# A change to a kernel

A Trainium2 kernel in raw Bass. Each change is traced through the code before it is run; then its result is given, and at the end why.

## The inputs

From the reference program:

~~~python
D_MODEL = 1024
BATCH = 1
SEQ = 256
DEPTH = 2
N_MIXERS = 2
N_SSM_LAYERS = (DEPTH + 1) // 2
N_ATT_LAYERS = DEPTH // 2
SSM_WIDTH = D_MODEL // 2
SSM_CH = 16
SSM_GROUPS = SSM_WIDTH // SSM_CH
SSM_STATE = 64
DT_MIN, DT_MAX = 1e-3, 1e-1
HEAD_DIM = 64
N_HEADS = D_MODEL // HEAD_DIM
N_KV_HEADS = N_HEADS // 4
KV_GROUP = N_HEADS // N_KV_HEADS
IDX_HEADS = max(4, D_MODEL // 128)
IDX_DIM = 64
TOPK_MAX = 256
Q_BLOCK = 128
ROPE_THETA = 10000.0
ATT_SPLITS = (N_HEADS * HEAD_DIM, N_KV_HEADS * HEAD_DIM, N_KV_HEADS * HEAD_DIM,
              IDX_HEADS * IDX_DIM, IDX_DIM, IDX_HEADS)
ATT_IN_COLS = sum(ATT_SPLITS)
D_FF = 4 * D_MODEL
NORM_EPS = 1e-6
DEPTH_2 = 1
SSD_EXPAND = 2
D_INNER = SSD_EXPAND * D_MODEL
SSD_HEAD_DIM = 64
SSD_HEADS = D_INNER // SSD_HEAD_DIM
SSD_GROUPS = 8
D_STATE = 128
SSD_CONV = 4
SSD_CHUNK = 128
SSD_CONV_DIM = D_INNER + 2 * SSD_GROUPS * D_STATE
SSD_NORM_GROUP = D_INNER // SSD_GROUPS
ATTN_WINDOWS = (128, 512, 2048)
ATTN_BLOCK = 128
def setup_inputs(seed=0):
    out = dict(first_inputs(seed))
    for name, value in second_inputs(seed + 1).items():
        if name != "x":
            out[name + "_2"] = value
    return out
def setup_inputs(seed=0):
    import zlib
    import numpy as np
    out = dict(_drawn_inputs(seed))
    spreads = {}
    factors = {'ssm_lam_re': 49.958,
     'norm1_g_2': 2.832,
     'ssd_conv_b_2': 8.0,
     'd_skip_2': 21.654,
     'ssd_norm_g_2': 4.318,
     'q_norm_g_2': 8.0,
     'k_norm_g_2': 8.0,
     'norm2_g_2': 3.214,
     'ffn_conv_b_2': 8.0}
    for name, (base, spread) in spreads.items():
        noise = np.random.default_rng([zlib.crc32(name.encode()), seed]).standard_normal(out[name].shape)
        drawn = base * np.exp(spread * noise) if base else spread * noise
        out[name] = __import__('jax').numpy.asarray(drawn.astype(out[name].dtype))
    for name, factor in factors.items():
        out[name] = (out[name] * factor).astype(out[name].dtype)
    return out
~~~

## The kernel

This version passes the check below. Parts that the changes do not touch are left out, as marked.

~~~python
import concourse.bass as bass
from concourse import mybir
from contextlib import ExitStack
import numpy as np
F32 = mybir.dt.float32
F32R = mybir.dt.float32r
BF16 = mybir.dt.bfloat16
I32 = mybir.dt.int32
ALU = mybir.AluOpType
ACT = mybir.ActivationFunctionType
AXIS = mybir.AxisListType
P = 128
SEQ = 256
TB = SEQ // P
D = 1024
KD = D // P
EPS = 1e-6
# ... lines 18 to 24 left out
NH, NKV, HD, IH, TOPK = 16, 4, 64, 8, 64
# ... lines 26 to 36 left out
AW = 3 * 8 * 64
# ... lines 38 to 42 left out
C_ID, C_UU, C_GT, C_NEGT, C_CAUS, C_DIL, C_COS, C_SIN, C_SEL, C_PAR = (
# ... lines 44 to 46 left out
R_CB, R_FB, R_SN, R_QG, R_KG = 0, 32, 76, 92, 93
# ... lines 48 to 50 left out
JOBS2 = [(2 * pr + hh, tb) for pr in range(4) for tb in range(TB) for hh in range(2)]
G_WX, G_WB, G_WC, G_BX, G_BB, G_BC, G_NG, G_D, G_DT, G_A, G_NB, G_END = 0, 8, 12, 16, 18, 19, 20, 22, 24, 32, 40, 52
N_S5, N_LATE = 9, 12
P_ATT, P_B2, P_SSD, P_WOUT2 = 37, 82, 111, 143
# ... lines 55 to 71 left out
    def link(self, ins):
        ins.then_inc(self.sem, 1)
        self.n += 1
        self.eng.wait_ge(self.sem, self.off + self.n)
# ... lines 76 to 81 left out
def build(nc, ins, out):
    ctx = ExitStack()
    with ctx:
# ... lines 85 to 87 left out
        def S(name):
            if name not in sems:
                sems[name] = ctx.enter_context(nc.semaphore(name))
            return sems[name]
        raw = sb("raw", [P, 2, 2, 1024])
        HI = sb("HI", [P, 4, 2048], F32R)
        LO = sb("LO", [P, 4, 2048], F32R)
        XH = sb("XH", [P, KD, SEQ], F32R)
        XL = sb("XL", [P, KD, SEQ], F32R)
        HH = sb("HH", [P, 2, 2, SEQ], F32R)
        HL = sb("HL", [P, 2, 2, SEQ], F32R)
        OH = HH[:, :, :, :].rearrange("p a b t -> p (a b) t")
        OL = HL[:, :, :, :].rearrange("p a b t -> p (a b) t")
# ... lines 101 to 108 left out
        gpost = sb("gpost", [P, D])
        gpre = sb("gpre", [P, D])
        half = sb("half", [P, 24])
# ... lines 112 to 120 left out
        acc = ctx.enter_context(nc.psum_tensor("acc", [P, TB, D], F32))
        wk = ctx.enter_context(nc.psum_tensor("wk", [P, 4, 512], F32))
        accf = acc[:, :, :].rearrange("p a n -> p (a n)")
        def carve(at, *shape):
            n = int(np.prod(shape))
            v = arena[:, at:at + n]
            if len(shape) == 2:
                return v.rearrange("p (a b) -> p a b", a=shape[0])
            if len(shape) == 3:
                return v.rearrange("p (a b c) -> p a b c", a=shape[0], b=shape[1])
            return v
        ident = cst[:, C_ID:C_ID + P]
# ... lines 133 to 135 left out
        def pcol(block, r):
            return cols[:, block, r:r + 1]
# ... lines 138 to 175 left out
        left = carve(10128, TB, SEQ)
        keep = carve(10640, TB, SEQ)
        p1 = carve(11152, 3, 512)
        pT1 = carve(12688, 2, 512)
        qk2 = carve(0, TB, AW)
# ... lines 181 to 197 stand in the diff
        xconv = carve(2568, 2, SEQ)
        xtanh = carve(3080, 2, SEQ)
        xsc = carve(3592, 2, 2, SEQ)
        bcpad = carve(4616, 2, 260)
        bconv = carve(5136, 2, SEQ)
# ... lines 203 to 218 left out
        yf = y[:, :, :].rearrange("p b n -> p (b n)")
# ... lines 220 to 232 left out
        def _(sp):
            ring = Ring()
            def load(a, b, shape):
# ... lines 236 to 238 left out
                for part, src in zip("ab", (a, b)):
                    if not first:
                        sp.wait_ge(S(f"lo_{part}"), piece - 1)
                    dst = raw[:, s % 2, "ab".index(part), 0:rows_k * n]
                    sp.dma_start(dst.rearrange("p (k n) -> p k n", n=n), src).then_inc(S(f"loaded_{part}{s % 2}"), 16)
# ... lines 244 to 321 left out
        SMALL = {P_ATT + 8: 8 * ATT_TAIL, P_B2: 8 * SH}
# ... lines 323 to 327 left out
        def low_part(eng, tensor_tensor, ring, part, n):
            s, _, piece = ring.next()
            m = n // 2
            cs = slice(0, m) if part == "a" else slice(m, n)
            eng.wait_ge(S(f"hi_{part}"), piece + 1)
            tensor_tensor(LO[:, s, cs], raw[:, s % 2, "ab".index(part), 0:m], HI[:, s, cs].bitcast(F32),
                          ALU.subtract).then_inc(S(f"lo_{part}"), 1)
        def turn_table(eng, link, i0, i1, at):
            e = e_tab[:, i0:i1]
            eng.tensor_copy(e[:, :, 0, 1:2], sm5[:, 5, i0:i1].unsqueeze(2))
            link(eng.tensor_copy(e[:, :, 1, 1:2], sm5[:, 4, i0:i1].unsqueeze(2)))
            L = 1
            while L < SEQ:
                n = min(L, SEQ - 1 - L)
                er, ei = e[:, :, 0, 1:1 + n], e[:, :, 1, 1:1 + n]
                ur = e[:, :, 0, L:L + 1].to_broadcast([P, i1 - i0, n])
                ui = e[:, :, 1, L:L + 1].to_broadcast([P, i1 - i0, n])
# ... lines 345 to 349 left out
                link(eng.tensor_tensor(nr, nr, tmp, ALU.subtract))
# ... lines 351 to 354 left out
        def _(pool):
            ring = Ring()
            steps = Steps(pool, S("pool_step"))
            G = nc.gpsimd
            nc.gpsimd.memset(ones[:, :], 1.0).then_inc(S("ones_set"), 1)
            steps.link(G.memset(half[:, :], -0.5))
            def row_rstd(e):
                for tb in range(TB):
                    cs = slice(tb, tb + 1)
# ... lines 364 to 373 stand in the diff
            def loop(turns, per, first):
                with pool.Fori(0, turns) as i:
                    ring.enter(i, per)
                    for j in range(4 * per):
# ... lines 378 to 380 left out
            upto(1)
            pool.wait_ge(S("sin5_ready"), 1)
            turn_table(G, steps.link, E_SPLIT, ST, 1536)
            upto(3)
            for i in range(ST):
                b = i % 2
                pool.wait_ge(S("bu_read"), i + 1)
                G.tensor_tensor(rotB[:, b, 0, :], rotB[:, b, 1, :], rotB[:, b, 0, :], ALU.subtract)\
# ... lines 389 to 392 left out
                G.tensor_tensor(prod_im[:, b, 0, :], zz[:, b, 0, :], e_tab[:, i, 1, :], ALU.mult)
                G.tensor_tensor(prod_im[:, b, 1, :], zz[:, b, 1, :], e_tab[:, i, 0, :], ALU.mult)\
                    .then_inc(S("xi5_ready"), 1)
            upto(6)
            row_rstd(1)
            row_rstd(2)
            upto(8)
            upto(5)
            loop(7, 1, 9)
            upto(P_ATT + 1)
            row_rstd(3)
            row_rstd(4)
            upto(P_ATT + 14)
            row_rstd(5)
            row_rstd(6)
            upto(P_ATT + 16)
            loop(7, 1, P_ATT + 17)
# ... lines 410 to 419 stand in the diff
                steps.enter(i, 0)
                for j in range(8):
                    low_part(pool, G.tensor_tensor, ring, "b", 2048)
            ring.leave(3)
            upto(P_WOUT2 + 5)
            row_rstd(9)
            upto(P_WOUT2 + 8)
            loop(9, 1, P_WOUT2 + 9)
            upto(P_WOUT2 + 4 + 43)
        @block.tensor
        def _(pe):
            ring = Ring()
            mm = nc.tensor.matmul
            def arrived():
                s, _, piece = ring.next()
                pe.wait_ge(S("lo_a"), piece + 1)
                pe.wait_ge(S("lo_b"), piece + 1)
                return s
            def used(ins):
                ins.then_inc(S("piece_done"), 1)
            def three(o, lh, ll, rh, rl, start, stop, skip=False):
                mm(o, lh, rh, start=start, stop=False, skip_group_check=skip)
                mm(o, lh, rl, start=False, stop=False, skip_group_check=skip)
                return mm(o, ll, rh, start=False, stop=stop, skip_group_check=skip)
            def ch_major(s, bank, paired=False):
                for j in range(2):
                    for k in range(KD):
                        w = (j * KD + k) * P if paired else k * 256 + j * P
                        last = three(wk[:, bank, j * SEQ:(j + 1) * SEQ], HI[:, s, w:w + P], LO[:, s, w:w + P],
                                     XH[:, k, :], XL[:, k, :], k == 0, k == KD - 1)
                return last
            def tok_major(s, outs, k0, kt, n, start, stop, xh=XH, xl=XL, skip=False):
                for tb in range(TB):
                    for k in range(kt):
                        ts = slice(tb * P, (tb + 1) * P)
                        last = three(outs(tb), xh[:, k0 + k, ts], xl[:, k0 + k, ts], HI[:, s, k * n:(k + 1) * n],
                                     LO[:, s, k * n:(k + 1) * n], start and k == 0, stop and k == kt - 1, skip)
                return last
            def clear_acc():
                for q in range(4):
                    mm(accf[:, q * 512:(q + 1) * 512], zero_bf[:, 0:P], zero_bf[:, :], start=True, stop=False,
                       skip_group_check=True)
            def down(s, tiles, last_group, kt=2):
                for tb in range(TB):
                    ts = slice(tb * P, (tb + 1) * P)
                    for kk in range(kt):
                        xh, xl = tiles(kk)
                        stop = last_group and kk == kt - 1
                        for lhs, w, end in ((xh, HI, False), (xh, LO, False), (xl, HI, stop)):
# ... lines 469 to 611 left out
            for job, (tb, h0, nh) in enumerate(IJOBS):
                if job >= 4:
                    pe.wait_ge(S("rel_read"), job - 3)
                K = P * (tb + 1)
                for b in range(nh):
                    hd = h0 + 2 * b
# ... lines 618 to 621 left out
            def scores1(n):
                tb, h0, nh = JOBS1[n]
                K = P * (tb + 1)
# ... lines 625 to 628 left out
                for b in range(nh):
                    hd = h0 + 2 * b
                    hs = slice(64 * (hd % 2), 64 * (hd % 2) + 64)
                    last = mm(wk[:, n % 4, b * K:(b + 1) * K], qT1[hs, hd // 2, tb * P:(tb + 1) * P],
                              kT1[hs, hd // 4, 0:K], start=True, stop=True)
                last.then_inc(S("s1_psum"), 1)
            def weighted1(n):
# ... lines 636 to 639 left out
                for b in range(4):
                    last = nc.tensor.transpose(accf[:, (n % 2) * 512 + b * P:(n % 2) * 512 + (b + 1) * P],
                                               p1[:, n % 3, b * P:(b + 1) * P], ident)
# ... lines 643 to 646 left out
                for b in range(nh):
                    hd = h0 + 2 * b
                    o = 1024 + (n % 2) * 512 + b * P
                    for kb in range(tb + 1):
                        last = mm(accf[64 * (hd % 2):64 * (hd % 2) + 64, o:o + P],
                                  pj[:, kb, VOFF + (hd // 4) * 64:VOFF + (hd // 4) * 64 + 64],
                                  pT1[:, n % 2, (b * (tb + 1) + kb) * P:(b * (tb + 1) + kb + 1) * P],
                                  start=(kb == 0), stop=(kb == tb))
# ... lines 655 to 663 left out
            for p in range(4):
                s = arrived()
                used(down(s, lambda kk: (XH[:, 2 * p + kk, :], XL[:, 2 * p + kk, :]), p == 3))
            mlp(1)
            norm_transpose(4)
# ... lines 669 to 706 stand in the diff
                if n >= 2:
                    pe.wait_ge(S("s2_read"), n - 1)
                hs = slice(64 * (hd % 2), 64 * (hd % 2) + 64)
                for gi in range(3):
                    o = (n % 2) * 1024 + gi * K
# ... lines 712 to 750 stand in the diff
            for p in range(2):
                s = arrived()
                used(down(s, lambda kk: (OH[:, 2 * p + kk, :], OL[:, 2 * p + kk, :]), p == 1))
            pe.wait_ge(S("merged_attn"), 1)
            clear_acc()
            def ssd_step(g, par, proj, ssd, fin, first=False):
                gpv = gp[:, 1 - par, :]
                def decay_rows(m):
                    b = m % 2
                    if m >= 2:
                        pe.wait_ge(S("L_read"), g * 4 - 4 + m - 1)
                    elif not first:
                        if m == 0:
                            pe.wait_ge(S("bc_read"), g)
                        elif not (isinstance(g, int) and g < 2):
                            pe.wait_ge(S("y_read"), g - 1)
                    a0 = gpv[:, G_A + m:G_A + m + 1].to_broadcast([P, P])
                    a1 = gpv[:, G_A + 4 + m:G_A + 5 + m].to_broadcast([P, P])
                    mm(wk[:, b, 0:P], id_bf[:, :], neg_bf[:, :], start=True, stop=False, skip_group_check=True)
                    mm(wk[:, b, 2 * P:3 * P], id_bf[:, :], neg_bf[:, :], start=False, stop=False, skip_group_check=True)
# ... lines 771 to 785 stand in the diff
                    for j in range(2):
                        last = mm(wk[:, 3, 0:SEQ], ones[:, :], sq2[:, j, :], start=(j == 0), stop=(j == 1))
                    last.then_inc(S("gn_psum"), 1)
                if ssd:
                    pe.wait_ge(S("xsc_ready"), g)
                    if fin:
                        pe.wait_ge(S("gn_read"), g - 1)
                    for j in range(2):
                        for tb in range(TB):
                            o = tb * 256 + j * P
                            last = nc.tensor.transpose(wk[:, 3, o:o + P], xsc[:, 1 - par, j, tb * P:(tb + 1) * P], ident)
                    last.then_inc(S("X_psum"), 1)
                    decay_rows(2)
                    decay_rows(3)
                if proj:
                    pe.wait_ge(S("z_read"), g + 1)
                    s = arrived()
                    used(ch_major(s, 2))
                if fin:
                    pe.wait_ge(S("Y_lo"), g - 1)
                    s = arrived()
                    end = isinstance(g, int) and g == 9
                    used(down(s, lambda kk: (HH[:, par, kk, :], HL[:, par, kk, :]), end))
                if ssd:
# ... lines 810 to 812 left out
                    mm(wk[:, 3, 0:SEQ], bc[:, 0, 0:P], bc[:, 1, :], start=True, stop=True)
                    mm(wk[:, 3, SEQ:SEQ + P], bc[:, 0, P:SEQ], bc[:, 1, P:SEQ], start=True, stop=True)\
                        .then_inc(S("CB_psum"), 1)
                if proj:
                    if ssd:
                        pe.wait_ge(S("L_read"), g * 4 - 1)
                    s = arrived()
                    used(ch_major(s, 0, True))
                if ssd:
                    for m in range(4):
# ... lines 823 to 825 left out
                        ps = slice(64 * (m % 2), 64 * (m % 2) + 64)
                        o = (m // 2) * SEQ
                        mm(wk[ps, 1, o:o + SEQ], Xt[:, 0, m * 64:(m + 1) * 64], Lm[:, m, 0:SEQ],
                           start=True, stop=False, skip_group_check=True)
                        last = mm(wk[ps, 1, o + P:o + SEQ], Xt[:, 1, m * 64:(m + 1) * 64], Lm[:, m, SEQ:SEQ + P],
# ... lines 831 to 881 left out
        def _(act):
# ... lines 883 to 894 left out
            with nc.allow_non_contiguous_dma(reason="two vectors of 32"):
                for dst, src in s5_loads(ins, rows, pair, braw, craw):
                    nc.scalar.dma_start(dst, src).then_inc(S("s5_in"), 16)
                nc.scalar.dma_start(cst[:, P:], ins["consts"][:, P:]).then_inc(S("consts_in"), 16)
                for dst, src in late_loads(ins, rows, alog, dtb):
                    nc.scalar.dma_start(dst, src).then_inc(S("late_in"), 16)
# ... lines 901 to 904 left out
            def hi_next():
# ... lines 906 to 909 left out
                for j, part in enumerate("ab"):
                    act.wait_ge(S(f"loaded_{part}{s % 2}"), k * 32 + (16 * (s // 2) + 16))
                    A(HI[:, s, j * m:(j + 1) * m], raw[:, s % 2, j, 0:m], ACT.Copy).then_inc(S(f"hi_{part}"), 1)
            def hi_to(n):
                while ring.n <= n:
                    hi_next()
            def done(n):
                act.wait_ge(S("piece_done"), n + 1)
            def squares(src, tb, sem, count):
                act.wait_ge(S(sem), count)
                A(y[:, tb, :], src[:, tb, :], ACT.Square, accum_out=ssq[:, tb:tb + 1]).then_inc(S("ssq_ready"), 1)
# ... lines 921 to 926 left out
            def xT_high(n):
                for q in range(4):
                    tb, b = q // 2, q % 2
                    act.wait_ge(S("xT_psum"), 4 * n + q + 1)
                    A(XH[:, 4 * b:4 * b + 4, tb * P:(tb + 1) * P], wk[:, q, :].rearrange("p (k t) -> p k t", k=4),
                      ACT.Copy).then_inc(S("xT_hi"), 1)
# ... lines 933 to 942 left out
            A(pairb[:, :], accf[:, P:P + 32], ACT.Copy).then_inc(S("cols_ready"), 1)
# ... lines 944 to 971 left out
            for q in range(4):
                act.wait_ge(S("yv_ready"), q + 1)
                steps.link(A(zf[:, q, :], yv[:, q, :], ACT.Gelu_apprx_tanh))
                A(XH[:, q, :], zf[:, q, :], ACT.Copy).then_inc(S("z_hi"), 1)
# ... lines 976 to 1020 left out
            for c in range(5):
# ... lines 1022 to 1025 left out
                for tb in range(TB):
                    b = 2 * (c % 2) + tb
                    last = A(pj[:, tb, c * 512:c * 512 + w], wk[:, b, 0:w], ACT.Copy)
                last.then_inc(S("pj_read"), 1)
            hi_to(P_ATT + 12)
            for n in range(10):
                tb, job = n // 5, n % 5
                act.wait_ge(S("qkT_psum"), n + 1)
                dst = [qT1[:, 0:4], qT1[:, 4:8], kT1, qiT, None][job]
                ts = slice(tb * P, (tb + 1) * P)
                if job == 4:
                    last = A(kiT[:, ts], wk[:, n % 4, 0:P], ACT.Copy)
                else:
                    last = A(dst[:, :, ts], wk[:, n % 4, :].rearrange("p (b t) -> p b t", b=4), ACT.Copy)
# ... lines 1040 to 1045 left out
            def exps1(n):
                tb, h0, nh = JOBS1[n]
                K = P * (tb + 1)
                act.wait_ge(S("m1_ready"), n + 1)
                for b in range(nh):
                    s = p1[:, n % 3, b * K:(b + 1) * K]
                    last = A(s, s, ACT.Exp, bias=small[:, n % 2, 1, b:b + 1], scale=HD ** -0.5,
                             accum_out=small[:, n % 2, 2, b:b + 1])
                last.then_inc(S("e1_ready"), 1)
            def copies1(n):
# ... lines 1056 to 1059 left out
                A(pT1[:, n % 2, :], accf[:, (n % 2) * 512:(n % 2 + 1) * 512], ACT.Copy).then_inc(S("pT1_ready"), 1)
                act.wait_ge(S("o1_psum"), n + 1)
                o = 1024 + (n % 2) * 512
                hs = slice(64 * (h0 % 2), 64 * (h0 % 2) + 64)
                A(XH[hs, h0 // 2:h0 // 2 + nh, tb * P:(tb + 1) * P],
                  accf[hs, o:o + nh * P].rearrange("p (a t) -> p a t", t=P), ACT.Copy).then_inc(S("o1_hi"), 1)
            exps1(0)
            for n in range(len(JOBS1)):
                if n + 1 < len(JOBS1):
                    exps1(n + 1)
                copies1(n)
            hi_to(P_ATT + 14)
            post(3, P_ATT + 12)
# ... lines 1073 to 1083 stand in the diff
                      scale=gcol).then_inc(S("qkT2_read"), 1)
            hi_to(P_B2 + 3)
            act.wait_ge(S("sp_arg"), 1)
            A(sp2[:, :, :], sp2[:, :, :], ACT.Exp).then_inc(S("sp_exp"), 1)
            for c in range(9):
# ... lines 1089 to 1102 stand in the diff
                         accf[:, 1024 + n * 32:1024 + (n + 1) * 32].rearrange("p (g m) -> p g m", g=SG),
# ... lines 1104 to 1138 stand in the diff
            def ssd_step(g, par, piece, proj, ssd, fin, splits, first=False):
                gpv = gp[:, 1 - par, :]
                def decays(m):
                    act.wait_ge(S("L_psum"), g * 4 - 4 + m + 1)
                    if not (isinstance(g, int) and g < 2):
                        act.wait_ge(S("y_psum"), g - 1)
                    for blk, c in ((0, 0), (1, 8), (2, 4)):
                        last = A(Lm[:, m, blk * P:(blk + 1) * P], wk[:, m % 2, blk * P:(blk + 1) * P], ACT.Exp,
                                 bias=gpv[:, G_NB + c + m:G_NB + c + m + 1])
# ... lines 1148 to 1157 stand in the diff
                        act.wait_ge(S("yz_ready"), g - 1)
                    A(zc[:, par, :, :], wk[:, 2, :].rearrange("p (j t) -> p j t", j=2), ACT.Copy, scale=0.5)\
# ... lines 1160 to 1165 stand in the diff
                if splits >= 3:
                    hi_next()
                if fin:
                    act.wait_ge(S("yn_ready"), g - 1)
                    A(HH[:, par, :, :], yn[:, :, :], ACT.Copy).then_inc(S("Y_hi"), 1)
                if proj:
# ... lines 1172 to 1174 left out
                    A(xpad[:, :, 3:3 + SEQ], wk[:, 2, :].rearrange("p (j t) -> p j t", j=2), ACT.Copy)\
# ... lines 1176 to 1178 left out
                if proj:
# ... lines 1180 to 1186 left out
                    A(bcpad[:, :, 3:3 + SEQ], wk[:, 0, :].rearrange("p (j t) -> p j t", j=2), ACT.Copy)\
# ... lines 1188 to 1195 left out
                if ssd:
# ... lines 1197 to 1199 left out
                    A(sq2[:, :, :], yz[:, 1 - par, :, :], ACT.Square).then_inc(S("sq_ready"), 1)
# ... lines 1201 to 1209 left out
            hi_to(P_WOUT2 + 2)
            for b in range(4):
                act.wait_ge(S("mT_psum"), b + 1)
                A(XH[:, 2 * b:2 * b + 2, :], wk[:, b, :].rearrange("p (k t) -> p k t", k=2), ACT.Copy)\
# ... lines 1214 to 1229 left out
            def ffn_hi(c, par):
                act.wait_ge(S("fh_ready"), c + 1)
                A(HH[:, par, 0, :], fhid[:, par, :], ACT.Copy).then_inc(S("f_hi"), 1)
# ... lines 1233 to 1252 left out
        def _(dve):
# ... lines 1254 to 1256 left out
            V = nc.vector
            TT, TS, STT = V.tensor_tensor, V.tensor_scalar, V.scalar_tensor_tensor
            def lo_next():
                low_part(dve, TT, ring, "a", size(ring.n))
            def lo_to(n):
                while ring.n <= n:
                    lo_next()
            def done(n):
                dve.wait_ge(S("piece_done"), n + 1)
            def rsqrt(v, t, r):
                link(TS(r.bitcast(I32), v.bitcast(I32), -0.5, 1597463007.0, ALU.mult, ALU.add))
                for _ in range(3):
                    link(STT(t, r, -0.5, r, ALU.mult, ALU.mult))
                    link(TT(t, t, v, ALU.mult))
                    link(STT(r, t, 1.5, r, ALU.add, ALU.mult))
# ... lines 1272 to 1277 left out
            def xT_low(n):
                for q in range(4):
                    tb, b = q // 2, q % 2
                    dve.wait_ge(S("xT_hi"), 4 * n + q + 1)
                    ks, ts = slice(4 * b, 4 * b + 4), slice(tb * P, (tb + 1) * P)
                    TT(XL[:, ks, ts], wk[:, q, :].rearrange("p (k t) -> p k t", k=4), XH[:, ks, ts].bitcast(F32),
                       ALU.subtract).then_inc(S("xT_lo"), 1)
# ... lines 1285 to 1319 left out
            TS(v5[6], v5[6], -1.0, float(np.pi / 2), ALU.mult, ALU.add).then_inc(S("ang5_ready"), 1)
# ... lines 1321 to 1381 left out
            def z_low(q):
                dve.wait_ge(S("z_hi"), q + 1)
                TT(XL[:, q, :], zf[:, q, :], XH[:, q, :].bitcast(F32), ALU.subtract).then_inc(S("z_lo"), 1)
# ... lines 1385 to 1425 left out
            def mlp(layer, first):
# ... lines 1427 to 1429 left out
                def hidden(c, par):
# ... lines 1431 to 1433 left out
                    TT(HL[:, par, :, :], sq_b[:, par, :].rearrange("p (j t) -> p j t", j=2),
                       HH[:, par, :, :].bitcast(F32), ALU.subtract).then_inc(S("hid_lo"), 1)
# ... lines 1436 to 1479 left out
            for tb in range(TB):
                K = P * (tb + 1)
                sc, lf, kp = score[:, tb, 0:K], left[:, tb, 0:K], keep[:, tb, 0:K]
                for job, (jtb, h0, nh) in enumerate(IJOBS):
# ... lines 1484 to 1486 left out
                    for b in range(nh):
                        hd = h0 + 2 * b
# ... lines 1489 to 1503 left out
            def masked1(n):
                tb, h0, nh = JOBS1[n]
                K = P * (tb + 1)
# ... lines 1507 to 1510 left out
                TT(s, wk[:, n % 4, :].rearrange("p (a k) -> p a k", a=nh),
                   keep[:, tb, 0:K].unsqueeze(1).to_broadcast([P, nh, K]), ALU.add).then_inc(S("s1_read"), 1)
# ... lines 1513 to 1516 left out
            def normed1(n):
                tb, h0, nh = JOBS1[n]
                K = P * (tb + 1)
# ... lines 1520 to 1524 left out
            def o1_low(n):
# ... lines 1526 to 1528 left out
                ts = slice(tb * P, (tb + 1) * P)
                hs = slice(64 * (h0 % 2), 64 * (h0 % 2) + 64)
                TT(XL[hs, h0 // 2:h0 // 2 + nh, ts], accf[hs, o:o + nh * P].rearrange("p (a t) -> p a t", t=P),
                   XH[hs, h0 // 2:h0 // 2 + nh, ts].bitcast(F32), ALU.subtract).then_inc(S("o1_lo"), 1)
# ... lines 1533 to 1541 left out
            lo_to(P_ATT + 14)
# ... lines 1543 to 1546 left out
            lo_to(P_B2 + 3)
            done(P_B2)
# ... lines 1549 to 1553 left out
            TS(sp1[:, :, :], sp1[:, :, :], 0.0, None, ALU.max).then_inc(S("sp_arg"), 1)
            dve.wait_ge(S("sp_exp"), 1)
            link(TS(sp3[:, :, :], sp2[:, :, :], 2.0, None, ALU.add))
            link(V.reciprocal(sp3[:, :, :], sp3[:, :, :]))
            link(TT(sp2[:, :, :], sp2[:, :, :], sp3[:, :, :], ALU.mult))
            link(TT(sp3[:, :, :], sp2[:, :, :], sp2[:, :, :], ALU.mult))
            link(TS(dt_tok[:, :, :], sp3[:, :, :], 2.0 / 17, 2.0 / 15, ALU.mult, ALU.add))
            for n in (13, 11, 9, 7, 5, 3, 1):
                link(TT(dt_tok[:, :, :], dt_tok[:, :, :], sp3[:, :, :], ALU.mult))
                link(TS(dt_tok[:, :, :], dt_tok[:, :, :], 2.0 / n, None, ALU.add))
# ... lines 1564 to 1567 left out
                last = STT(a_tok[:, tb, :], dt_tok[:, tb, :], -1.0, alog[:, :], ALU.mult, ALU.mult)
            last.then_inc(S("a_ready"), 1)
            dve.wait_ge(S("a_ready"), 1)
            for tb in range(TB):
                for at, t in ((G_DT, dt_tok), (G_A, a_tok)):
# ... lines 1573 to 1601 stand in the diff
                dve.wait_ge(S("s2_read"), n + 1)
                link(V.tensor_reduce(small[:, n % 2, 0, 0:1], s, AXIS.X, ALU.max))
                TS(small[:, n % 2, 1, 0:1], small[:, n % 2, 0, 0:1], -HD ** -0.5, None, ALU.mult)\
                    .then_inc(S("m2_ready"), 1)
            def normed2(n):
# ... lines 1607 to 1630 stand in the diff
            link(TS(g_ssd[:, :, :], g_ssd[:, :, :], 0.5, 0.5, ALU.mult, ALU.add))
            done(P_SSD - 1)
            for tb in range(TB):
                last = TT(y[:, tb, :], y[:, tb, :], acc[:, tb, :], ALU.mult)
            V.memset(xpad[:, :, 0:3], 0.0)
            V.memset(bcpad[:, :, 0:3], 0.0).then_inc(S("merged_attn"), 1)
            dve.wait_ge(S("merged_attn"), 1)
            lo_to(P_SSD + 2)
            def conv4(dst, src, w, b):
                link(TS(dst, src[:, 0:SEQ], w[0], b, ALU.mult, ALU.add))
                for k in (1, 2):
                    link(STT(dst, src[:, k:k + SEQ], w[k], dst, ALU.mult, ALU.add))
                return STT(dst, src[:, 3:3 + SEQ], w[3], dst, ALU.mult, ALU.add)
            def ssd_step(g, par, proj, ssd, fin, splits, first=False):
# ... lines 1645 to 1649 left out
                if fin:
                    dve.wait_ge(S("gn_psum"), g - 1)
                    TS(gv_[:, :], wk[:, 3, 0:SEQ], 1.0 / 256, EPS, ALU.mult, ALU.add).then_inc(S("gn_read"), 1)
                    dve.wait_ge(S("gn_read"), g - 1)
                    rsqrt(gv_[:, :], gt_[:, :], gr_[:, :])
# ... lines 1655 to 1658 left out
                if proj:
                    gi = g if isinstance(g, int) else g
                    V.tensor_copy(gpn, gpall[:, bass.ds(gi, 1), :].rearrange("p a n -> p (a n)"))\
                        .then_inc(S("gp_ready"), 1)
                    dve.wait_ge(S("gp_ready"), g + 1)
                if ssd:
# ... lines 1665 to 1667 left out
                    for tb in range(TB):
                        last = TT(Xt[:, tb, :].rearrange("p (m d) -> p m d", m=4),
                                  wk[:, 3, tb * SEQ:(tb + 1) * SEQ].rearrange("p (m d) -> p m d", m=4),
                                  gpv[:, G_DT + 4 * tb:G_DT + 4 * tb + 4].unsqueeze(2).to_broadcast([P, 4, HD]), ALU.mult)
                    last.then_inc(S("X_read"), 1)
                if fin:
                    dve.wait_ge(S("Y_hi"), g - 1)
                    TT(HL[:, par, :, :], yn[:, :, :], HH[:, par, :, :].bitcast(F32), ALU.subtract)\
# ... lines 1676 to 1688 left out
                if ssd:
                    dve.wait_ge(S("CB_psum"), g)
                    V.tensor_copy(cbs[:, :], wk[:, 3, 0:384]).then_inc(S("CB_read"), 1)
# ... lines 1692 to 1741 left out
            for b in range(4):
                dve.wait_ge(S("mT_hi"), b + 1)
                TT(XL[:, 2 * b:2 * b + 2, :], wk[:, b, :].rearrange("p (k t) -> p k t", k=2),
                   XH[:, 2 * b:2 * b + 2, :].bitcast(F32), ALU.subtract).then_inc(S("mT_lo"), 1)
# ... lines 1746 to 1820 left out
        for part in range(2):
            loads.append((rows[at:at + 1, 2, 64 * part:64 * part + 64], ins[name]))
    return loads
def constants():
# ... lines 1825 to 1835 left out
    half = HD // 2
# ... lines 1837 to 1839 left out
    for b in range(TB):
        ts = slice(b * P, (b + 1) * P)
# ... lines 1842 to 1868 left out
~~~

## The check

Each version is built for the chip and then run in the instruction-level simulator with its race detector on. The run must end, and the outputs must be finite and agree with the reference within bounds. A version can fail by a data race, a semaphore race, a deadlock, NaN or inf, wrong values, a read of memory that it has not written, or a refusal by the build. The simulator fills memory that was never written with NaN and refuses most reads of bytes that still belong to an earlier tile.

## Change 1, to the kernel above

~~~diff
--- before.py
+++ after.py
@@ -181,17 +181,18 @@
         v2 = carve(3072, TB, AW)
         qT2 = carve(6144, 12, SEQ)
         kT2 = carve(9216, 12, SEQ)
-        p2 = carve(0, 2, 768)
-        pT2 = carve(1536, 2, 768)
+        p2 = carve(0, 3, 768)
+        pT2 = [carve(2304, 768), gpost[:, 0:768]]
+        sqh = y[:, :, :].rearrange("p b n -> p (b n)").rearrange("p (u m) -> p u m", u=2)
         g_ssd = carve(12288, TB, D)
         dt_tok = carve(14336, TB, SH)
         a_tok = carve(14400, TB, SH)
         sp1 = carve(14464, TB, SH)
         sp2 = carve(14528, TB, SH)
         sp3 = carve(14592, TB, SH)
-        hv2 = carve(14656, 24)
-        ht2 = carve(14680, 24)
-        hr2 = carve(14704, 24)
+        hv2 = carve(14656, 16)
+        ht2 = carve(14680, 16)
+        hr2 = carve(14704, 16)
         zc = carve(0, 2, 2, SEQ)
         zt = carve(1024, 2, 2, SEQ)
         xpad = carve(2048, 2, 260)
@@ -364,10 +365,6 @@
                     pool.wait_ge(S("ssq_ready"), TB * e + tb + 1)
                     steps.link(G.tensor_scalar(nv[:, cs], ssq[:, cs], 1.0 / D, EPS, ALU.mult, ALU.add))
                     G.tensor_tensor(rstd[:, cs], nv[:, cs], half[:, cs], ALU.pow).then_inc(S("rstd_ready"), 1)
-            def head_rstd(which):
-                for tb in range(TB):
-                    pool.wait_ge(S("hv_ready"), TB * which + tb + 1)
-                    G.tensor_tensor(hr2[:, :], hv2[:, :], half[:, :], ALU.pow).then_inc(S("hr_ready"), 1)
             def upto(n):
                 while ring.n <= n:
                     low_part(pool, nc.gpsimd.tensor_tensor, ring, "b", size(ring.n))
@@ -410,10 +407,6 @@
             upto(P_B2 + 1)
             row_rstd(7)
             row_rstd(8)
-            upto(P_B2 + 9)
-            head_rstd(0)
-            upto(P_B2 + 22)
-            head_rstd(1)
             upto(P_SSD + 5)
             with pool.Fori(0, 3) as i:
                 ring.enter(i, 2)
@@ -669,38 +662,53 @@
             xT_wait(4)
             s = arrived()
             used(tok_major(s, lambda tb: wk[:, tb, 0:SH], 0, KD, SH, True, True))
-            def qk_transpose(which):
+            def qk_transpose(c):
+                j = c % 6 if c < 3 else c - 3
+                pe.wait_ge(S("qk2_normed"), j + 1)
                 for tb in range(TB):
-                    for t in range(3):
-                        n = which * 6 + tb * 3 + t
-                        if n == 0 or n == 6:
-                            pe.wait_ge(S("qk2_ready"), which + 1)
-                        if n >= 2:
-                            pe.wait_ge(S("qkT2_read"), n - 1)
-                        for b in range(4):
-                            c = (t * 4 + b) * P
-                            last = nc.tensor.transpose(accf[:, (n % 2) * 512 + b * P:(n % 2) * 512 + (b + 1) * P],
-                                                       qk2[:, tb, c:c + P], ident)
-                        last.then_inc(S("qkT2_psum"), 1)
+                    n = TB * j + tb
+                    if n >= 2:
+                        pe.wait_ge(S("qkT2_read"), n - 1)
+                    for b in range(4):
+                        col = (c % 3) * 512 + b * P
+                        last = nc.tensor.transpose(accf[:, (n % 2) * 512 + b * P:(n % 2) * 512 + (b + 1) * P],
+                                                   qk2[:, tb, col:col + P], ident)
+                    last.then_inc(S("qkT2_psum"), 1)
             for c in range(9):
                 if c == 0:
                     pe.wait_ge(S("dt_read"), 1)
+                elif 5 <= c < 8:
+                    pe.wait_ge(S("v2_read"), c - 4)
                 elif c >= 2:
-                    pe.wait_ge(S("qkv2_read"), c - 1)
-                for half in range(2):
+                    pe.wait_ge(S("qk2_normed"), c - 1 if c < 5 else c - 4)
+                for part in range(2):
                     s = arrived()
-                    last = tok_major(s, lambda tb: wk[:, 2 * (c % 2) + tb, :], 4 * half, 4, 512, half == 0, half == 1)
+                    last = tok_major(s, lambda tb: wk[:, 2 * (c % 2) + tb, :], 4 * part, 4, 512, part == 0, part == 1)
                     used(last)
-                if c == 5:
-                    qk_transpose(0)
+                if c >= 1 and not 3 <= c - 1 < 6:
+                    qk_transpose(c - 1)
             pe.wait_ge(S("a_ready"), 1)
             UU, GT = cst[:, C_UU:C_UU + P], cst[:, C_GT:C_GT + P]
             for n, (lhs, b) in enumerate(((UU, 0), (UU, 1), (GT, 0))):
                 last = mm(accf[:, 1024 + n * 32:1024 + (n + 1) * 32], lhs, a_tok[:, b, :], start=True, stop=True)
             last.then_inc(S("cs_psum"), 1)
-            qk_transpose(1)
+            gate_slot = [0]
+            def gate_half(c, tb):
+                if tb == 0:
+                    if c >= 1:
+                        pe.wait_ge(S("gate_read"), c)
+                    gate_slot[0] = arrived()
+                s = gate_slot[0]
+                for k in range(KD):
+                    ts = slice(tb * P, (tb + 1) * P)
+                    last = three(accf[:, 1536 + tb * 256:1536 + (tb + 1) * 256], XH[:, k, ts], XL[:, k, ts],
+                                 HI[:, s, k * 256:(k + 1) * 256], LO[:, s, k * 256:(k + 1) * 256], k == 0, k == KD - 1)
+                if tb == 1:
+                    used(last)
+            gate_half(0, 0)
+            gate_half(0, 1)
+            qk_transpose(8)
             pe.wait_ge(S("qkT2_read"), 12)
-            pe.wait_ge(S("qkv2_read"), 9)
             def scores2(n):
                 hd, tb = JOBS2[n]
                 K = P * (tb + 1)
@@ -712,39 +720,42 @@
                     last = mm(wkf[:, o:o + K], qT2[hs, gi * 4 + hd // 2, tb * P:(tb + 1) * P],
                               kT2[hs, gi * 4 + hd // 2, 0:K], start=True, stop=True)
                 last.then_inc(S("s2_psum"), 1)
+            def transposed2(n):
+                hd, tb = JOBS2[n]
+                pe.wait_ge(S("p2_ready"), n + 1)
+                if n >= 1:
+                    pe.wait_ge(S("pT2_ready"), n)
+                for b in range(3 * (tb + 1)):
+                    last = nc.tensor.transpose(accf[:, b * P:(b + 1) * P], p2[:, n % 3, b * P:(b + 1) * P], ident)
+                last.then_inc(S("pT2_psum"), 1)
             def weighted2(n):
                 hd, tb = JOBS2[n]
                 nb = 3 * (tb + 1)
-                pe.wait_ge(S("p2_ready"), n + 1)
-                if n >= 1:
-                    pe.wait_ge(S("pT2_ready"), n)
-                for b in range(nb):
-                    last = nc.tensor.transpose(accf[:, b * P:(b + 1) * P], p2[:, n % 2, b * P:(b + 1) * P], ident)
-                last.then_inc(S("pT2_psum"), 1)
                 pe.wait_ge(S("pT2_ready"), n + 1)
-                if n >= 2 and n % 2 == 0:
-                    pe.wait_ge(S("o2_lo"), n // 2)
+                if n >= 4 and n % 2 == 0:
+                    pe.wait_ge(S("o2_lo"), n // 2 - 1)
                 elif n == 0:
                     pe.wait_ge(S("cs_read"), 1)
+                o = 1024 + (n // 2 % 2) * P
                 for b in range(nb):
                     gi, kb = b // (tb + 1), b % (tb + 1)
                     c = gi * 512 + hd * 64
-                    last = mm(accf[64 * (hd % 2):64 * (hd % 2) + 64, 1024:1024 + P], v2[:, kb, c:c + 64],
-                              pT2[:, n % 2, b * P:(b + 1) * P], start=(b == 0), stop=(b == nb - 1))
+                    last = mm(accf[64 * (hd % 2):64 * (hd % 2) + 64, o:o + P], v2[:, kb, c:c + 64],
+                              pT2[n % 2][:, b * P:(b + 1) * P], start=(b == 0), stop=(b == nb - 1))
                 if n % 2:
                     last.then_inc(S("o2_psum"), 1)
-            def gate_piece(c):
-                if c >= 1:
-                    pe.wait_ge(S("gate_read"), c)
-                s = arrived()
-                used(tok_major(s, lambda tb: accf[:, 1536 + tb * 256:1536 + (tb + 1) * 256], 0, KD, 256, True, True))
+            N2 = len(JOBS2)
             scores2(0)
-            for n in range(16):
-                if n + 1 < 16:
-                    scores2(n + 1)
-                if n % 2 == 0:
-                    gate_piece(n // 2)
-                weighted2(n)
+            scores2(1)
+            for n in range(N2 + 1):
+                if n + 2 < N2:
+                    scores2(n + 2)
+                if n < N2:
+                    transposed2(n)
+                if n >= 1:
+                    weighted2(n - 1)
+                if n < 14:
+                    gate_half(1 + n // 2, n % 2)
             pe.wait_ge(S("o2_lo"), 8)
             pe.wait_ge(S("gate_read"), 8)
             clear_acc()
@@ -771,15 +782,15 @@
                     mm(wk[:, b, 0:P], a0, cst[:, C_UU:C_UU + P], start=False, stop=False, skip_group_check=True)
                     mm(wk[:, b, P:3 * P], a1, cst[:, C_UU:C_UU + 2 * P], start=False, stop=True,
                        skip_group_check=True).then_inc(S("L_psum"), 1)
-                if ssd:
-                    pe.wait_ge(S("gp_ready"), g)
-                    decay_rows(0)
-                    decay_rows(1)
                 if proj:
                     if not first:
                         pe.wait_ge(S("xs_read"), g)
                     s = arrived()
                     used(ch_major(s, 2))
+                if ssd:
+                    pe.wait_ge(S("gp_ready"), g)
+                    decay_rows(0)
+                    decay_rows(1)
                 if fin:
                     pe.wait_ge(S("sq_ready"), g - 1)
                     pe.wait_ge(S("CB_read"), g - 1)
@@ -1073,11 +1084,11 @@
             mlp(1, P_ATT + 13)
             pre(3)
             xT_high(4)
-            def qk_evac(which):
-                gcol = pcol(2, R_QG if which == 0 else R_KG)
-                dst = qT2 if which == 0 else kT2
-                for n in range(6 * which, 6 * which + 6):
-                    tb, t = (n % 6) // 3, n % 3
+            def qk_evac(c):
+                gcol = pcol(2, R_QG if c < 3 else R_KG)
+                dst, t = (qT2 if c < 3 else kT2), c % 3
+                for tb in range(TB):
+                    n = TB * (c if c < 3 else c - 3) + tb
                     act.wait_ge(S("qkT2_psum"), n + 1)
                     A(dst[:, 4 * t:4 * t + 4, tb * P:(tb + 1) * P],
                       accf[:, (n % 2) * 512:(n % 2 + 1) * 512].rearrange("p (b t) -> p b t", b=4), ACT.Copy,
@@ -1089,14 +1100,18 @@
                 n = P_B2 + 1 + 2 * c + 1
                 hi_to(n + 3)
                 done(n)
-                dst = v2 if 3 <= c < 6 else qk2
-                if c == 6:
-                    act.wait_ge(S("qkT2_psum"), 6)
-                for tb in range(TB):
-                    last = A(dst[:, tb, (c % 3) * 512:(c % 3 + 1) * 512], wk[:, 2 * (c % 2) + tb, :], ACT.Copy)
-                last.then_inc(S("qkv2_read"), 1)
-                if c == 5:
-                    qk_evac(0)
+                if 3 <= c < 6:
+                    for tb in range(TB):
+                        last = A(v2[:, tb, (c - 3) * 512:(c - 2) * 512], wk[:, 2 * (c % 2) + tb, :], ACT.Copy)
+                    last.then_inc(S("v2_read"), 1)
+                else:
+                    j = c if c < 3 else c - 3
+                    if j >= 2:
+                        act.wait_ge(S("qk2_normed"), j - 1)
+                    A(sqh[:, j % 2, :], wk[:, 2 * (c % 2):2 * (c % 2) + 2, :].rearrange("p b n -> p (b n)"), ACT.Square)\
+                        .then_inc(S("qk2_sq"), 1)
+                if c >= 1 and not 3 <= c - 1 < 6:
+                    qk_evac(c - 1)
             act.wait_ge(S("cs_psum"), 1)
             for n in range(3):
                 last = A(gpall[:, :, G_NB + 4 * n:G_NB + 4 * n + 4],
@@ -1104,35 +1119,44 @@
                          ACT.Copy, scale=(-1.0 if n < 2 else 1.0))
             last.then_inc(S("cs_read"), 1)
             hi_to(P_B2 + 22)
-            qk_evac(1)
             def exps2(n):
                 hd, tb = JOBS2[n]
                 act.wait_ge(S("m2_ready"), n + 1)
-                s = p2[:, n % 2, 0:3 * P * (tb + 1)]
+                s = p2[:, n % 3, 0:3 * P * (tb + 1)]
                 A(s, s, ACT.Exp, bias=small[:, n % 2, 1, 0:1], scale=HD ** -0.5,
                   accum_out=small[:, n % 2, 2, 0:1]).then_inc(S("e2_ready"), 1)
             def copies2(n):
                 hd, tb = JOBS2[n]
                 w = 3 * P * (tb + 1)
                 act.wait_ge(S("pT2_psum"), n + 1)
-                A(pT2[:, n % 2, 0:w], accf[:, 0:w], ACT.Copy).then_inc(S("pT2_ready"), 1)
-                if n % 2:
-                    act.wait_ge(S("o2_psum"), n // 2 + 1)
-                    A(OH[:, hd // 2, tb * P:(tb + 1) * P], accf[:, 1024:1024 + P], ACT.Copy).then_inc(S("o2_hi"), 1)
+                A(pT2[n % 2][:, 0:w], accf[:, 0:w], ACT.Copy).then_inc(S("pT2_ready"), 1)
+            def o2_high(j):
+                hd, tb = JOBS2[2 * j + 1]
+                act.wait_ge(S("o2_psum"), j + 1)
+                o = 1024 + (j % 2) * P
+                A(OH[:, hd // 2, tb * P:(tb + 1) * P], accf[:, o:o + P], ACT.Copy).then_inc(S("o2_hi"), 1)
             def gate_evac(c):
                 done(P_B2 + 19 + c)
                 dst = g_ssd if c < 4 else y
                 A(dst[:, :, (c % 4) * 256:(c % 4 + 1) * 256],
                   accf[:, 1536:2048].rearrange("p (b n) -> p b n", b=TB), ACT.Tanh, scale=0.5)\
                     .then_inc(S("gate_read"), 1)
+            gate_evac(0)
+            qk_evac(8)
+            N2 = len(JOBS2)
             exps2(0)
-            for n in range(16):
-                if n + 1 < 16:
-                    exps2(n + 1)
-                if n % 2 == 0:
-                    hi_to(P_B2 + 19 + n // 2 + 3)
-                    gate_evac(n // 2)
-                copies2(n)
+            exps2(1)
+            for n in range(N2 + 1):
+                if n < N2:
+                    copies2(n)
+                if n + 2 < N2:
+                    exps2(n + 2)
+                if n >= 1 and n % 2 == 0:
+                    o2_high(n // 2 - 1)
+                if n < 14 and n % 2 == 0:
+                    hi_to(P_B2 + 19 + n // 2 + 4)
+                elif n < 14:
+                    gate_evac(1 + n // 2)
             hi_to(P_SSD + 1)
             act.wait_ge(S("merged_attn"), 1)
             hi_to(P_SSD + 2)
@@ -1148,10 +1172,6 @@
                     last.then_inc(S("L_read"), 1)
                 if splits != 3:
                     hi_next()
-                if ssd:
-                    act.wait_ge(S("gp_ready"), g)
-                    decays(0)
-                    decays(1)
                 if proj:
                     done(piece)
                     if not (isinstance(g, int) and g < 2):
@@ -1160,6 +1180,10 @@
                         .then_inc(S("z_read"), 1)
                     act.wait_ge(S("z_read"), g + 1)
                     A(zt[:, par, :, :], zc[:, par, :, :], ACT.Tanh).then_inc(S("zt_ready"), 1)
+                if ssd:
+                    act.wait_ge(S("gp_ready"), g)
+                    decays(0)
+                    decays(1)
                 if ssd:
                     decays(2)
                     decays(3)
@@ -1573,29 +1597,29 @@
                     last = V.tensor_copy(gpall[:, :, at + 4 * tb:at + 4 * tb + 4],
                                          t[:, tb, :].rearrange("p (g m) -> p g m", g=SG))
             link(last)
-            def head_norm(which):
-                dve.wait_ge(S("qkv2_read"), 3 if which == 0 else 9)
+            def head_norm(c):
+                j, t = (c if c < 3 else c - 3), c % 3
+                dve.wait_ge(S("qk2_sq"), j + 1)
+                link(V.tensor_reduce(hv2[:, :], sqh[:, j % 2, :].rearrange("p (a d) -> p a d", d=HD), AXIS.X, ALU.add))
+                link(TS(hv2[:, :], hv2[:, :], 1.0 / HD, EPS, ALU.mult, ALU.add))
+                rsqrt(hv2[:, :], ht2[:, :], hr2[:, :])
                 for tb in range(TB):
-                    x = qk2[:, tb, :].rearrange("p (a d) -> p a d", d=HD)
-                    link(TT(yf[:, 0:AW], qk2[:, tb, :], qk2[:, tb, :], ALU.mult))
-                    link(V.tensor_reduce(hv2[:, :], yf[:, 0:AW].rearrange("p (a d) -> p a d", d=HD), AXIS.X, ALU.add))
-                    TS(hv2[:, :], hv2[:, :], 1.0 / HD, EPS, ALU.mult, ALU.add).then_inc(S("hv_ready"), 1)
-                    dve.wait_ge(S("hr_ready"), TB * which + tb + 1)
-                    last = TT(x, x, hr2[:, :].unsqueeze(2).to_broadcast([P, 24, HD]), ALU.mult)
-                    if tb == 0:
-                        link(last)
-                last.then_inc(S("qk2_ready"), 1)
-            lo_to(P_B2 + 9)
-            head_norm(0)
+                    last = TT(qk2[:, tb, t * 512:(t + 1) * 512].rearrange("p (a d) -> p a d", d=HD),
+                              wk[:, 2 * (c % 2) + tb, :].rearrange("p (a d) -> p a d", d=HD),
+                              hr2[:, 8 * tb:8 * tb + 8].unsqueeze(2).to_broadcast([P, 8, HD]), ALU.mult)
+                last.then_inc(S("qk2_normed"), 1)
+            for c in range(9):
+                lo_to(P_B2 + 1 + 2 * c + 1 + 3)
+                if not 3 <= c < 6:
+                    head_norm(c)
             lo_to(P_B2 + 22)
-            head_norm(1)
             def masked2(n):
                 hd, tb = JOBS2[n]
                 K = P * (tb + 1)
                 dve.wait_ge(S("s2_psum"), n + 1)
-                if n >= 2:
-                    dve.wait_ge(S("pT2_psum"), n - 1)
-                s = p2[:, n % 2, 0:3 * K]
+                if n >= 3:
+                    dve.wait_ge(S("pT2_psum"), n - 2)
+                s = p2[:, n % 3, 0:3 * K]
                 o = (n % 2) * 1024
                 TT(s.rearrange("p (g k) -> p g k", g=3), wkf[:, o:o + 3 * K].rearrange("p (g k) -> p g k", g=3),
                    dilm[:, :, SEQ - K:SEQ], ALU.add).then_inc(S("s2_read"), 1)
@@ -1607,24 +1631,28 @@
                 hd, tb = JOBS2[n]
                 dve.wait_ge(S("e2_ready"), n + 1)
                 link(V.reciprocal(small[:, n % 2, 3, 0:1], small[:, n % 2, 2, 0:1]))
-                s = p2[:, n % 2, 0:3 * P * (tb + 1)]
+                s = p2[:, n % 3, 0:3 * P * (tb + 1)]
                 TS(s, s, small[:, n % 2, 3, 0:1], None, ALU.mult).then_inc(S("p2_ready"), 1)
             def o2_low(j):
                 hd, tb = JOBS2[2 * j + 1]
                 ts = slice(tb * P, (tb + 1) * P)
                 dve.wait_ge(S("o2_hi"), j + 1)
-                TT(OL[:, hd // 2, ts], accf[:, 1024:1024 + P], OH[:, hd // 2, ts].bitcast(F32), ALU.subtract)\
+                o = 1024 + (j % 2) * P
+                TT(OL[:, hd // 2, ts], accf[:, o:o + P], OH[:, hd // 2, ts].bitcast(F32), ALU.subtract)\
                     .then_inc(S("o2_lo"), 1)
+            N2 = len(JOBS2)
             masked2(0)
-            for n in range(16):
-                if n + 1 < 16:
-                    masked2(n + 1)
-                if n % 2 == 0:
-                    lo_to(P_B2 + 19 + n // 2 + 3)
-                normed2(n)
-                if n % 2 == 0 and n >= 2:
+            masked2(1)
+            normed2(0)
+            for n in range(N2 + 1):
+                if n + 1 < N2:
+                    normed2(n + 1)
+                if n + 2 < N2:
+                    masked2(n + 2)
+                if n >= 1 and n % 2 == 0:
                     o2_low(n // 2 - 1)
-            o2_low(7)
+                if n < 14 and n % 2 == 0:
+                    lo_to(P_B2 + 19 + n // 2 + 4)
             lo_to(P_SSD + 1)
             dve.wait_ge(S("gate_read"), 8)
             TS(yf, yf, 0.5, 0.5, ALU.mult, ALU.add)
~~~

### Trace

1. Hunks in order.
 - Carves: `p2` has three slots (0..2304), `pT2` is arena 2304..3072 plus `gpost[:, 0:768]`, `sqh` is a view of `y`, and `hv2/ht2/hr2` are 16 wide.
 - Pool: `head_rstd` and its two calls go.
 - PE projection: `qk_transpose(c)` per chunk, with waits on `qk2_normed` and `v2_read`. `gate_half` writes accf 1536..2047.
 - PE attention: `transposed2` and `weighted2` are split, and o2 has two slots at accf 1024 and 1152.
 - PE SSD: rows 0 and 1 of the decays come after the z projection.
 - ACT: `qk_evac(c)`, Square into `sqh`, the `copies2`/`o2_high` split, gate order, SSD order.
 - DVE: `head_norm(c)` with `rsqrt`, `masked2`/`normed2` skewed by one, `o2_low` slots.

2. Space. `qk2` is 0..3072 and `v2` starts at 3072. `p2` plus `pT2[0]` ends at 2304+768 = 3072, so the fit is exact. The first `p2` write follows `s2_psum` 1, which follows `qkT2_read` 12, so every transpose of `qk2` is over.

3. Does `gpost` still hold a needed weight? Row statistic 8 is followed only by 9, with no post between. The load lines are left out. Nothing printed contradicts the reuse.

4. Head norm layout. ACT writes `sqh[:, j % 2, :]` as (tb, 512). The reduce with d=64 gives 16 sums, index 8*tb+head, and the multiply takes `hr2[:, 8 * tb:8 * tb + 8]`. `rsqrt` links every step. For j=2 the Square waits `qk2_normed` 1, so slot 0 has been reduced. `y` was last transposed for `xT_psum`, which ACT waited for in `xT_high(4)`.

5. wk banks in the c loop. c=2 waits `qk2_normed` 1 (c=0), c=3 waits 2, c=4 waits 3 (c=2). c=5,6,7 wait `v2_read` 1,2,3 (c=3,4,5), and c=8 waits `qk2_normed` 4, which is c=6 (j=3). Each reader of the reused pair is covered. `scores2` reuses c=7 and c=8 banks after `qkT2_read` 12, which needs `qk2_normed` 6.

6. Transposes run after c=1,2,3,7,8 for chunks 0,1,2,6,7, then chunk 8. n=2j+tb runs 0..11, and ACT evacuates in the same order. Chunk 6 overwrites columns 0..511 of `qk2` only after `qk2_sq` 4, whose pieces PE finished after transposing chunks 0 to 2.

7. Piece ring. c uses P_B2+1..18, the gates 101..108, and the two down pieces 109 and 110. ACT c=1 does `hi_to` 89, needing piece 85, PE's first at c=1. DVE has low parts to 87 before `head_norm(0)`, so PE c=1 is not blocked. At c=8 DVE reaches 103, and `gate_half(0, 0)` needs 101. `hi_to(104)` needs piece 100, the end of c=8.

8. Attention loop, is there a cycle? n=0: PE `scores2(2)` needs `s2_read` 1. `transposed2(0)` needs `p2_ready` 1, from `normed2(0)` after `exps2(0)`. `gate_half(1, 0)` needs `gate_read` 1, issued before the ACT loop. n=1: `gate_evac(1)` needs piece 102, used at `gate_half(1, 1)` the same trip. n=2: ACT `hi_to(106)` needs 102, done. n=12: `hi_to(111)` needs 107, done at PE n=11. n=16: `weighted2(15)` gives `o2_psum` 8, then `o2_high(7)` and `o2_low(7)`. No cycle appears.

9. Slots of `p2` and `pT2`. `masked2(3)` waits `pT2_psum` 1, transposition of job 0. `copies2(2)` follows `pT2_psum` 3, issued after `weighted2(0)` on PE, and matmuls complete in order. `small[:, 0]` is rewritten by `masked2(2)` after `normed2(0)` and `exps2(0)`. These close.

10. The o2 slots. The old line `pe.wait_ge(S("o2_lo"), n // 2)` kept PE out until DVE had read the pair. The new one starts at n=4 with `n // 2 - 1`. By bytes, j=2 rewrites slot 0 after `o2_lo` 1, which is right. By bank, both 1024..1151 and 1152..1279 lie in 1024..1535, accf's third bank. Does anything order `weighted2(2)` with the readers of job pair 0?

11. `weighted2(2)` runs at PE n=3. Its waits: `scores2(5)` needs `s2_read` 4 (DVE trip 1), `transposed2(3)` needs `p2_ready` 4 and `pT2_ready` 3, and it needs `pT2_ready` 3 itself. On ACT, `copies2(2)` and `exps2(4)` stand before `o2_high(0)`. On DVE, `normed2(3)` stands before `o2_low(0)`. `gate_half(2, 0)` waits `gate_read` 2, from ACT trip 1. None of these is behind `o2_high(0)` or `o2_low(0)`. PE may thus write partitions 0..63 of the bank while ACT or DVE reads all 128 partitions of it. The Trainium skill's PSUM page says such a pair collides per bank and quadrant even at disjoint columns, and asks for semaphores by bank. The same holds for j=1 reads against `weighted2(4)`, which waits only `o2_lo` 1, and so on.

12. How likely is an overlap in time? Between `weighted2(1)` and `weighted2(2)` PE has 24 gate matmuls, three score matmuls and the transposes, so the readers would often be done. A check by ordering would still see the pair as unordered, whereas a check by bytes or by actual time might not.

13. Gate bank: both halves are in accf 1536..2047. The next piece waits `gate_read`, and ACT waits the piece's completion. The start of half 1 clears only bits, and half 0 is complete.

14. SSD order. PE now does `ch_major(s, 2)` and then rows 0 and 1. ACT does `done(piece)`, z, tanh, then the decays, the same order. `gp_ready` g and `y_read` g-1 come from the preceding step, and `z_read` g+1 is given before PE's second bank-2 use. `yz_ready` g-1 also belongs to an earlier step. No cycle shows in the printed lines.

15. Weighing. Layout, counts and byte reuse close. The remaining fault is the unordered sharing of accf's third bank by `weighted2(2)` and `o2_high(0)`/`o2_low(0)`, a PSUM bank conflict if the detector works by ordering. The forecast is that one, with real doubt because the bytes are disjoint and the timing is loose.

Verdict before the run: it fails with a data race (chance of passing: 45 in 100).

### Result

The version failed with a data race.

~~~text
PsumBankConflict: PSUM bank conflict (core 0): PE WRITE(acc) and the earlier Activation READ(acc) both use PSUM bank 2, partitions 0-31, and nothing orders them: the earlier instruction is Activation instruction #500 and engine PE is only synchronized with Activation instructions through #498.
Prior Instruction I-7032 : ACT Activation wait:S[o2_psum]>=1 out=[dt.float32r@HH_set:[[1024, 128], [1, 128]]] in=[dt.float32@acc_set+1024:[[2048, 128], [1, 128]], 0, 1, 0] func=ActivationFunctionType.Copy  update:S[o2_hi]++1
Current Instruction I-4102 :  PE Matmult wait:S[pT2_ready]>=3 out=[dt.float32@acc_set+1152:[[2048, 64], [1, 128]]] in=[dt.float32@arena_set+2304:[[15520, 128], [1, 128]], dt.float32@arena_set+3072:[[15520, 128], [1, 64]]] start_tensor_calc=True stop_tensor_calc=False tile_size=(128, 64) tile_position=(0, 0) 
~~~

## Trying a fix

Steps 10 and 11 found it: instruction I-4102 is the first matmul of `weighted2(2)`, writing `acc` column 1152, and I-7032 is `o2_high(0)`, reading column 1024. No other bank is free, so the pair wait on `o2_lo` has to return.

~~~diff
--- before.py
+++ after.py
@@ -733,6 +733,6 @@
                 nb = 3 * (tb + 1)
                 pe.wait_ge(S("pT2_ready"), n + 1)
-                if n >= 4 and n % 2 == 0:
-                    pe.wait_ge(S("o2_lo"), n // 2 - 1)
+                if n >= 2 and n % 2 == 0:
+                    pe.wait_ge(S("o2_lo"), n // 2)
                 elif n == 0:
                     pe.wait_ge(S("cs_read"), 1)
~~~

`weighted2(2j+2)` now waits for `o2_lo` j+1, hence for both readers of pair j. ACT and DVE reach them in trip 2j+2, needing only PE work through that trip; PE waits in trip 2j+3, so no cycle arises. The transposes, scores and gate banks already wait for their readers. What may still show lies later: the reuse of `gpost`, whose loads are left out, or the reordered SSD step. Chance of passing: 77 in 100.

The patched version passed the check.

The run confirms that the restored `o2_lo` wait orders PE behind both readers and makes no cycle, and shows no second fault; the patched version was not run on a chip. The patch cures the fault and orders no more than the bank needs. It gives up the overlap of PE's writes for one pair with the reads of the pair before. The slot at 1152 stays but gains nothing now. The reuse of `gpost` and the new SSD order passed along with it, neither tested alone.

## Why change 1 failed

The rule, in the message and on the PSUM page of the Trainium skill, is one engine at a time per bank and quadrant, whatever the columns. In the first kernel `pe.wait_ge(S("o2_lo"), n // 2)` from n = 2 held PE until DVE had read the pair. `o2_low` itself waits `o2_hi`, so that one wait covered both readers.

A chip would be harmed if the accesses overlapped: the page reports collisions at disjoint columns, with wrong reads. The run does not tell whether they overlap here.

The trace in hindsight. Steps 10 and 11 decided it and hold. The waits that step 11 lists before `weighted2(2)` leave out the `lo_a` and `lo_b` waits of `arrived()`, which change nothing. The 24 gate matmuls and three score matmuls of step 12 recount correctly. The result settles the doubt in steps 12 and 15: the check goes by ordering and by bank, so disjoint bytes and loose timing do not excuse the pair. Step 3 rested on left-out load lines for `gpost`; the patched version keeps that reuse and passed. No second fault showed.

To carry over. When a PSUM result is given a second slot and its wait is relaxed by one turn, check that the slots lie in different banks, or at least in different quadrants; with two slots in one bank and quadrant the next write still has to be ordered behind the readers.
